# A change to a kernel

A Trainium2 kernel in raw Bass. Each change is traced through the code before it is run; then its result is given, and at the end why.

## The inputs

From the reference program:

~~~python
D_MODEL = 1024
BATCH = 1
SEQ = 512
DEPTH = 2
DEC_BATCH = 8
DEC_SEQ = 8
PAST_LEN = 4096
PAGE_SIZE = 128
D_MIX = D_MODEL
D_CONV = D_MIX // 4
CONV_WIDTH = 31
N_GDN_HEADS = 4
GDN_HEAD_DIM = D_MIX // (2 * N_GDN_HEADS)
D_GDN = N_GDN_HEADS * GDN_HEAD_DIM
GDN_CONV = 4
GDN_CHUNK = 64
D_LRU = D_MIX - D_CONV - D_GDN
N_LRU_BLOCKS = 4
LRU_BLOCK = D_LRU // N_LRU_BLOCKS
LRU_CONV = 4
LRU_C = 8.0
D_FF = 2816
N_EXPERTS = 8
TOP_K = 2
D_FF_EXPERT = 1408
MOE_BLOCK = 128
N_DENSE_LAYERS = (DEPTH + 1) // 2
N_MOE_LAYERS = DEPTH // 2
EPS = 1e-6
IN_SIZES = (D_CONV, D_CONV, 3 * D_GDN, D_GDN, N_GDN_HEADS, N_GDN_HEADS, D_LRU, D_LRU)
D_IN = sum(IN_SIZES)
kernel_name = 'hybrid_conv_gdn_rglru_adaln_step'
~~~

## The kernel

This version passes the check below. Parts that the changes do not touch are left out, as marked.

~~~python
from contextlib import ExitStack
import concourse.bass as bass
from concourse import mybir
F32 = mybir.dt.float32
U32 = mybir.dt.uint32
F32R = mybir.dt.float32r
ALU = mybir.AluOpType
ACT = mybir.ActivationFunctionType
AX_X = mybir.AxisListType.X
P = 128
L = 2
TP = 512
NB = 8
NS = 8
TS = NB * NS
T = TP + TS
HN = T // 2
HP = TP - HN
G9 = NB + 1
D = 1024
KD = D // P
M_ADA = 6 * KD
M_IN = 24
FF = 22
NE = 8
FE = 11
H = 4
WA = 31
WQ = 4
EPS = 1e-6
RING = 4
SLOT = FE * P
WK = KD * P
# ... lines 34 to 42 left out
ROUNDS = max(-(-min(T, 2 * T // (r + 1)) // CAPS[r]) for r in range(NE))
# ... lines 44 to 50 left out
CW = WQ - 1 + TP + NB * (WQ - 1 + NS)
# ... lines 52 to 57 left out
NCH = 5
C_ID, C_TRI, C_BTRI, C_BONE, C_BM, C_IOTA, C_LVL = 0, 128, 256, 320, 384, 392, 400
# ... lines 60 to 68 left out
    _n += _w
# ... lines 70 to 86 stand in the diff
        _f += _nf
        _t += _nt
LOG1P = [1.0 / (2 * i + 1) for i in range(9, 0, -1)]
def build(nc, io):
    ctx = ExitStack()
    with ctx:
        sb = lambda name, shape, dt=F32: ctx.enter_context(nc.sbuf_tensor(name, shape, dt))
# ... lines 94 to 96 left out
        ring_f = sb("ring", [P, RING3 * SLOT])
        RS = sb("RS", [P, T])
        EPSC = sb("EPSC", [P, 2])
        SQ = sb("SQ", [P, 2, T])
        CO = sb("CO", [P, C_END])
# ... lines 102 to 107 stand in the diff
        WAB = sb("WAB", [P, L, KD, 2 * H])
# ... lines 109 to 113 left out
        ABt = sb("ABt", [P, NCH, 2 * H])
        SM = sb("SM", [P, 16, NCH * H])
        LM = sb("LM", [P, L, 8, 2])
# ... lines 117 to 134 left out
        with ExitStack() as mixers:
            mixer_sb = lambda name, shape: mixers.enter_context(nc.sbuf_tensor(name, shape, F32))
            PJ = mixer_sb("PJ", [P, M_IN * CW])
            UA = mixer_sb("UA", [P, 2, CA])
            QC = mixer_sb("QC", [P, 12, T])
            XA = mixer_sb("XA", [P, 2, T])
            XL = mixer_sb("XL", [P, 2, T])
            SPR = mixer_sb("SPR", [P, H, P])
            SS = mixer_sb("SS", [P, NB, H, P])
            SC = mixer_sb("SC", [P, 2, NB, WA - 1])
# ... lines 145 to 151 stand in the diff
            HH, HL = split_sb("HH", [P, KD, T]), split_sb("HL", [P, KD, T])
# ... lines 153 to 160 left out
        RX = sb("RX", [P, RAW - RING, WK])
        UH, UL = sb("UH", [P, HIGHS, WK], F32R), sb("UL", [P, HIGHS, WK], F32R)
# ... lines 163 to 172 stand in the diff
        AF = hf[:, 0:2 * T].rearrange("p (b t) -> p b t", b=2)
# ... lines 174 to 189 left out
        ident, tri = CO[:, C_ID:C_ID + P], CO[:, C_TRI:C_TRI + P]
        btri, bone = CO[0:TS, C_BTRI:C_BTRI + TS], CO[0:TS, C_BONE:C_BONE + TS]
        bm, iota = CO[0:TS, C_BM:C_BM + NB], CO[:, C_IOTA:C_IOTA + NE]
# ... lines 193 to 208 stand in the diff
        S = {n: sem(n) for n in names}
# ... lines 210 to 215 stand in the diff
        L8 = [16 * len(range(s, F_ALL, RING)) for s in range(RING)] + [16 * len(range(s, B_FFN, RING3)) for s in range(RING3)] + [0]
        def wait_landed8(eng, rd, q):
            eng.wait_ge(landed8[q % RAW], rd * (16 * NE * NT // RAW) + (L8[q % RAW] + 16 * (q // RAW + 1)))
        free_m, free_s = [S["free_m0"], S["free_m1"]], [S["free_s0"], S["free_s1"]]
        block = ctx.enter_context(nc.Block())
        def slot_of(f0, s):
# ... lines 222 to 251 stand in the diff
                        sp.dma_start(pads, CO[:, 0:D].unsqueeze(1).broadcast_to([P, ROUNDS * TOT // P, D])).then_inc(S["xs_filled"], 16)
                stream(lambda j, s: io["w_out"][l, j * 4 + s], FILL["out", l], KD, 4)
# ... lines 254 to 258 left out
                if l % 2 == 0:
                    for hv in range(2):
                        for i in range(G3):
                            g = hv * G3 + i
                            src, w = (io["ffn_gu"][hv * 2 * FE + i], WK) if i < 2 * FE else (io["ffn_dn"][hv, i - 2 * FE], SLOT)
# ... lines 264 to 267 left out
                else:
# ... lines 269 to 272 left out
                    with sp.Fori(0, rounds) as rd:
                        for q in range(NE * NT):
# ... lines 275 to 282 left out
                            src = io["moe_gu"][expert[p], t] if t < 2 * FE else io["moe_dn"][expert[p], t - 2 * FE]
# ... lines 284 to 291 left out
        tg = lambda g: pair(wk(9 + g))
# ... lines 293 to 307 stand in the diff
                for a in range(2):
                    if 2 * c + a > 0:
                        pe.wait_ge(S["lru_t"], 4 * l + 2 * c + a)
                    mm(PB[5][:, 0:HN], WL[:, a, c, :], XL[:, c, 0:HN], start=True, stop=True)
# ... lines 312 to 317 stand in the diff
                    if r == 0:
                        pe.wait_ge(S["conv_a"], 2 * l + c + 1)
                        src = XA[:, c, :]
                    else:
                        pe.wait_ge(S["ln_sub"], 2 * (l + 1))
                        pe.wait_ge(S["ln_sq"], 2 * l + c + 1)
                        src = SQ[:, c, :]
                    mm(PB[5][:, 0:HN], ONES[:], src[:, 0:HN], start=(c == 0), stop=(c == 1))
                    end = mm(PB[6][:, 0:HN], ONES[:], src[:, HN:T], start=(c == 0), stop=(c == 1))
# ... lines 327 to 332 stand in the diff
            mm(PB[7][0:TS, 80:84], btri, g[0:TS, 16:20], start=True, stop=True)
            mm(PB[7][:, 84:100], ONES[:], g[:, 0:16], start=True, stop=True)
# ... lines 335 to 347 stand in the diff
            for hh in range(H):
                pe.wait_ge(S["l2_sq"], H * l + hh + 1)
                for n in range(NCH):
# ... lines 351 to 366 stand in the diff
# ... lines 367 to 395 left out
            for n in range(NCH):
# ... lines 397 to 424 left out
                z1 = sum(chunk(i)[2] for i in range(n + 1)) + len(LVL_ALL) * l
                pe.wait_ge(S["t_done"], 2 * z1)
# ... lines 427 to 438 stand in the diff
# ... lines 439 to 573 left out
        def moe_pe(pe, l):
# ... lines 575 to 577 left out
            pe.sem_inc(S["mw_used"], 1)
# ... lines 579 to 628 left out
            for n in range(NCH):
# ... lines 630 to 637 left out
                end.then_inc(S["cmb_pe"], 1)
        @block.tensor
        def _(pe):
# ... lines 641 to 647 stand in the diff
                    mm(PB[6][:, 0:HN], ONES[:], SQ[:, k % 2, HN:T], start=(k == 0), stop=(k == KD - 1)).then_inc(S["sq_used"], 1)
            def tile_mms(slot, b):
                for k in range(KD):
                    w = ring[:, slot, k * P:(k + 1) * P]
                    mm(PM[b][:, 0:HN], w, hT[:, k, 0:HN], start=(k == 0), stop=(k == KD - 1))
                    end = mm(PS[b][:, 0:HN], w, hT[:, k, HN:T], start=(k == 0), stop=(k == KD - 1))
                end.then_inc(S["w_used"], 1)
            def wait_free(b, count):
                pe.wait_ge(free_m[b], count)
                pe.wait_ge(free_s[b], count)
# ... lines 658 to 676 stand in the diff
                    rnd(j, False)
            for l in range(L):
                norm_sums(2 * l)
# ... lines 680 to 691 stand in the diff
# ... lines 692 to 696 left out
                end.then_inc(S["ab_pe"], 1)
# ... lines 698 to 703 stand in the diff
# ... lines 704 to 709 left out
                else:
# ... lines 711 to 717 stand in the diff
            for i in range(12):
                act.wait_ge(S["conv_q"], 12 * l + i + 1)
# ... lines 720 to 728 stand in the diff
                    bias = LM[:, l, 6 + a, c:c + 1]
                    fn(lw(a)[:, c, 0:HN], PB[5][:, 0:HN], ACT.Tanh, scale=0.5, bias=bias)
                    fn(lw(a)[:, c, HN:T], PB[6][:, 0:HN], ACT.Tanh, scale=0.5, bias=bias).then_inc(S["lru_t"], 1)
# ... lines 732 to 753 left out
# ... lines 754 to 774 stand in the diff
            for fr in free_m + free_s:
                act.wait_ge(fr, (TILE["z", l] + M_Z) // 2)
            fn(pj[:, ZT:ZT + H, SO - TP:CW], pj[:, ZT:ZT + H, SO - TP:CW], ACT.Silu).then_inc(S["silu_z"], 1)
# ... lines 778 to 803 left out
            def norm_root(u):
# ... lines 805 to 808 left out
# ... lines 809 to 815 stand in the diff
            exp_pairs(0)
            for n in range(NCH):
# ... lines 818 to 845 left out
                fn(hT[:, 2:2 + H, tok], b4(3, P, m), ACT.Copy).then_inc(S["o_copied"], 1)
                if n < 4:
                    act.wait_ge(S["st_pe"], 4 * l + n + 1)
# ... lines 849 to 855 stand in the diff
                act.wait_ge(S["w3_used"], last_use)
            act.activation(high, raw, ACT.Copy).then_inc(S["wh_ready"], 1)
# ... lines 858 to 992 left out
        def _(act):
            fn = act.activation
            def squares(q):
# ... lines 996 to 1002 stand in the diff
                    if KD * q + k >= 2:
                        act.wait_ge(S["sq_used"], KD * q + k - 1)
                    fn(SQ[:, k % 2, :], xT[:, k, :], ACT.Square).then_inc(S["sq_ready"], 1)
            def root(q):
                act.wait_ge(S["sq_used"], KD * (q + 1))
# ... lines 1008 to 1015 stand in the diff
                smp = row[:, SO:CW].rearrange("p (b c) -> p b c", c=WQ - 1 + NS)[:, :, WQ - 1:]
                fn(smp, pv_s(PS[b][:, HP:HN]), ACT.Copy).then_inc(free_s[b], 1)
            def modulate(q):
                l, w = q // 2, q % 2
                act.wait_ge(S["mod_done"], MOD_BATCH[q])
                for k in range(KD):
# ... lines 1022 to 1061 stand in the diff
                if l % 2 == 0:
# ... lines 1063 to 1067 left out
        def mixer_dve(dve, l, then, log1p_steps, modulation):
            t0 = TILE["in", l]
            for c in range(2):
                dve.wait_ge(free_s[c], t0 // 2 + 2)
                sv = lambda ap: ap.rearrange("p (b c) -> p b c", c=WQ - 1 + NS)[:, :, WQ - 1:]
                dve.scalar_tensor_tensor(UA[:, c, WA - 1:AO], pj[:, A_GATE + c, WQ - 1:SO], 1.0, pj[:, A_VAL + c, WQ - 1:SO], ALU.add, ALU.mult).then_inc(S["glu_ready"], 1)
# ... lines 1074 to 1080 stand in the diff
                    smp = src[:, so:].rearrange("p (b c) -> p b c", c=step)[:, :, k:k + NS]
# ... lines 1082 to 1115 left out
            b3 = lambda ap: ap.unsqueeze(1).broadcast_to([P, NCH, H])
# ... lines 1117 to 1124 stand in the diff
            dve.tensor_scalar(sm(2), sm(11), 0.5, 0.5, ALU.mult, ALU.add).then_inc(S["small_ready"], 1)
# ... lines 1126 to 1130 left out
                dve.scalar_tensor_tensor(XA[:, c, HN:T], PB[6][:, 0:HN], -1.0 / 256, XA[:, c, HN:T], ALU.mult, ALU.add).then_inc(S["ln_sub"], 1)
# ... lines 1132 to 1139 left out
            then(dve.tensor_tensor(sq, sq, ti, ALU.mult))
# ... lines 1141 to 1147 stand in the diff
            for c in range(2):
# ... lines 1149 to 1164 left out
            dve.sem_inc(S["ln_used"], 1)
# ... lines 1166 to 1171 left out
            dve.tensor_tensor(sm(7), sm(5), sm(4), ALU.subtract).then_inc(S["small_ready"], 1)
            dve.wait_ge(S["lru_scan"], 2 * (l + 1))
            dve.wait_ge(S["yc_sqrt"], 2 * (l + 1))
            then(dve.reciprocal(RS[:], RS[:]))
# ... lines 1176 to 1191 stand in the diff
            def decay_pairs(n):
# ... lines 1193 to 1229 left out
            for n in range(NCH):
                tok, m, levels = chunk(n)
                q = NCH * l + n
                col = lambda i, hh, rows=m: SM[0:rows, i, n * H + hh:n * H + hh + 1]
# ... lines 1234 to 1283 left out
                        dve.tensor_scalar(w4(7 + b % 2)[0:TS], w4(0)[0:TS], bm[:, b:b + 1], None, ALU.mult).then_inc(S["sm_mask"], 1)
# ... lines 1285 to 1290 left out
                dve.scalar_tensor_tensor(SS[:, b, hh, :], SS[:, b, hh, :], ELS[:, b, hh:hh + 1], b4(6 + b % 2)[:, hh, :], ALU.mult, ALU.add).then_inc(S["sm_upd"], 1)
# ... lines 1292 to 1299 left out
                dve.tensor_tensor(AL[:, pair, :], AF[:, pair % 2, :], f32(AH[:, pair, :]), ALU.subtract).then_inc(S["al_ready"], 1)
# ... lines 1301 to 1317 left out
                        dve.sem_inc(S["af_ready"], 1)
# ... lines 1319 to 1327 left out
                        dve.tensor_tensor(xm[:, TP:T], xm[:, TP:T], tmp, ALU.add).then_inc(S["x_ready"], 2)
        def moe_dve(dve, l, then):
# ... lines 1330 to 1342 left out
            dve.tensor_copy(ORD[:], EX[0:1, 6, :]).then_inc(S["nr_ready"], 1)
# ... lines 1344 to 1350 left out
            dve.scalar_tensor_tensor(NR[:], OV[0:1, 0:1], 1.0, OV[0:1, 1:2], ALU.add, ALU.add).then_inc(S["nr_ready"], 1)
# ... lines 1352 to 1367 left out
            dve.tensor_copy(ROWU[:], ROWF[:]).then_inc(S["nr_ready"], 1)
            rounds = dve.value_load(NR[0:1, 0:1], min_val=1, max_val=ROUNDS)
            dve.sem_inc(S["mw_low"], 1)
# ... lines 1371 to 1375 left out
                dve.tensor_tensor(UL[:, s, :], raw8(i % RAW), f32(UH[:, s, :]), ALU.subtract).then_inc(S["mw_low"], 1)
# ... lines 1377 to 1430 left out
            for n in range(NCH):
# ... lines 1432 to 1434 left out
# ... lines 1435 to 1441 stand in the diff
# ... lines 1442 to 1466 left out
            dve.tensor_tensor(G12[:, 0, :], MX[:, :, 1], MX[:, :, 0], ALU.subtract).then_inc(S["lam_abs"], 1)
# ... lines 1468 to 1479 left out
        def _(dve):
# ... lines 1481 to 1495 left out
# ... lines 1496 to 1505 stand in the diff
# ... lines 1506 to 1508 left out
                dve.sem_inc(S["mod_done"], 1)
# ... lines 1510 to 1526 left out
            def residual_at(l, b, m, g0):
# ... lines 1528 to 1532 left out
# ... lines 1533 to 1538 stand in the diff
            then(dve.memset(EPSC[:, 1:2], EPS * EPS * P))
# ... lines 1540 to 1546 left out
            dve.scalar_tensor_tensor(LM[:, :, 0, :], lam, -1.0, lam, ALU.mult, ALU.min).then_inc(S["lam_abs"], 1)
# ... lines 1548 to 1554 left out
            for l in range(L):
                norm_apply(2 * l)
                mixer_dve(dve, l, then, log1p_steps, modulation)
                f0 = FILL["out", l]
# ... lines 1559 to 1565 left out
                        dve.tensor_tensor(xm[:, TP:T], xm[:, TP:T], tmp, ALU.add).then_inc(S["x_ready"], 2)
# ... lines 1567 to 1574 left out
        def _(pool):
# ... lines 1576 to 1580 left out
            for l in range(L):
                if l > 0:
                    pool.wait_ge(S["out_states"], 16 * 7 * l)
# ... lines 1584 to 1597 stand in the diff
# ... lines 1598 to 1602 left out
                pool.sem_inc(S["pads_ready"], 1)
# ... lines 1604 to 1608 left out
                for i in range(14):
                    m = LRU_X + i if i < 2 else QKV + i - 2
                    pool.wait_ge(free_m[m % 2], (TILE["in", l] + m) // 2 + 1)
# ... lines 1612 to 1621 stand in the diff
                    rows = lambda ap: ap[0:m, :].unsqueeze(1).broadcast_to([m, H, m])
                    if n > 0:
# ... lines 1624 to 1630 stand in the diff
# ... lines 1631 to 1684 left out
    w_in = a["w_in"]
# ... lines 1686 to 1707 left out
        "w_ada": _tiles(np, a["w_ada"]).reshape(L * M_ADA, P, KD * P), "w_in": _tiles(np, w24).reshape(L, M_IN, P, KD * P),
# ... lines 1709 to 1718 left out
_OUT = {"y": (P, KD, T), "n_a": (L, P, 2, NB, WA - 1), "n_ap": (L, P, 2, WA - 1), "n_q": (L, P, 14, G9, WQ - 1),
        "n_l": (L, P, 2 * G9), "n_dp": (L, P, H, P), "n_d": (L, P, NB, H, P)}
def kernel(**inputs):
# ... lines 1722 to 1726 left out
    io = {k: nc.dram_tensor("in_" + k, v.shape, F32, kind="ExternalInput").ap() for k, v in arrays.items()}
    io.update({k: nc.dram_tensor("out_" + k, s, F32, kind="ExternalOutput").ap() for k, s in _OUT.items()})
# ... lines 1729 to 1741 left out
~~~

## The check

Each version is built for the chip and then run in the instruction-level simulator with its race detector on. The run must end, and the outputs must be finite and agree with the reference within bounds. A version can fail by a data race, a semaphore race, a deadlock, NaN or inf, wrong values, a read of memory that it has not written, or a refusal by the build. The simulator fills memory that was never written with NaN and refuses most reads of bytes that still belong to an earlier tile. The race detector takes semaphore waits and drains, with what follows from them, as order. Queue order serves between TensorE's matmuls and transposes, except in the row-tile case below; on another engine it does not order a compute instruction's write after an earlier compute instruction's read, whatever the distance. It also counts as data races, when nothing orders them, two engines on one PSUM bank and 32-partition quadrant, reads included; two matmuls from different row tiles of one tiling mode into one bank and quadrant; and two Pool instructions in which different Q7 cores both read or both write the same 16 partitions, the cores being counted from each operand's start partition. A wait on an engine's compute instruction covers its earlier compute instructions. Most reads of SBUF or PSUM bytes last written under another tensor's name are refused, padding included.

## Change 1, to the kernel above

~~~diff
--- before.py
+++ after.py
@@ -70,17 +70,19 @@
 PCOLS = _n
 M_Z = H
 M_CONV = M_IN - M_Z
-ADA_WITH, ADA_MID = (2, 1), (KD * 2, 0)
-ADA_FIRST = L * M_ADA - sum(ADA_WITH) * M_CONV - sum(ADA_MID)
-ADA_BATCH = (0, ADA_FIRST, ADA_FIRST + ADA_WITH[0] * M_CONV, L * M_ADA - ADA_WITH[1] * M_CONV, L * M_ADA)
+AG = 4
+ADA_WITH, ADA_MID = (2, 1), (5, 0)
+IN_ROUNDS = M_CONV // 4
+ADA_FIRST = L * M_ADA // AG - sum(ADA_WITH) * IN_ROUNDS - sum(ADA_MID)
+ADA_BATCH = (0, ADA_FIRST, ADA_FIRST + ADA_WITH[0] * IN_ROUNDS, L * M_ADA // AG - ADA_WITH[1] * IN_ROUNDS, L * M_ADA // AG)
 ADA0 = (ADA_BATCH[1], ADA_BATCH[3])
 IN_BATCH = (1, 3)
+ADA_AFTER = ((0, 2), (1,))
 MOD_BATCH = {0: 1, 1: 2, 2: 3, 3: 4}
 FILL, TILE = {}, {}
 _f = _t = 0
 for _l in range(L):
-    _stages = [("ada", ADA_FIRST, 0)] if _l == 0 else []
-    _stages += [("in", (1 + ADA_WITH[_l]) * M_CONV, M_CONV), ("z", M_Z, M_Z), ("mid", ADA_MID[_l], 0), ("out", KD, KD)]
+    _stages = [("in", M_CONV, M_CONV), ("z", M_Z, M_Z), ("out", KD, KD)]
     _stages += [("ffn", 0, 2 * G3)] if _l % 2 == 0 else []
     for _s, _nf, _nt in _stages:
         FILL[_s, _l], TILE[_s, _l] = _f, _t
@@ -102,6 +104,7 @@
         ONES = sb("ONES", [P, P])
         PA = sb("PA", [P, L, PCOLS])
         CT = sb("CT", [P, KD, G9])
+        CQ = sb("CQ", [P, KD, P // AG])
         MOD = sb("MOD", [P, L, M_ADA, G9])
         AM = sb("AM", [P, 2 * L, KD, G9])
         TMP = sb("TMP", [P, 2, TS])
@@ -145,7 +148,7 @@
             SCQ = mixer_sb("SCQ", [P, 14, NB, WQ - 1])
             NA = mixer_sb("NA", [P, 2, NB, WA - 1])
             NQ = mixer_sb("NQ", [P, 14, G9, WQ - 1])
-            MROW = mixer_sb("MROW", [G9, 2, P])
+            MROW = mixer_sb("MROW", [P, 2, P])
             WL = mixer_sb("WL", [P, 2, 2, P])
         with ExitStack() as dense:
             split_sb = lambda name, shape: dense.enter_context(nc.sbuf_tensor(name, shape, F32R))
@@ -163,10 +166,12 @@
         xs_d = nc.dram_tensor("moe_in", (ROUNDS * TOT, D), F32, kind="Internal").ap()
         ys_d = nc.dram_tensor("moe_out", (ROUNDS * TOT, D), F32, kind="Internal").ap()
         PB = [ctx.enter_context(nc.psum_tensor(f"PB{i}", [P, 512], F32)) for i in range(8)]
-        ROW = [PB[7 - b][0:G9, 0:P] for b in range(2)]
-        MID_ROW = [PB[2 * b][0:G9, 0:P] for b in range(2)]
+        ROW = [PB[7 - b][:, 0:P] for b in range(2)]
+        MID_ROW = [PB[2 - 2 * b][:, 0:P] for b in range(2)]
         PM, PS = [PB[0], PB[2]], [PB[1], PB[3]]
         pj = PJ[:, :].rearrange("p (m c) -> p m c", c=CW)
+        ada_buf = [SS[:].rearrange("p b h c -> p (b h c)").rearrange("p (s c) -> p s c", s=AG),
+                   QC[:].rearrange("p i t -> p (i t)")[:, 0:AG * WK].rearrange("p (s c) -> p s c", s=AG)]
         ring = ring_f[:, 0:RING * WK].rearrange("p (s c) -> p s c", s=RING)
         raw3 = lambda s, w: ring_f[:, s * SLOT:s * SLOT + w]
         hf = hT[:].rearrange("p k t -> p (k t)")
@@ -193,16 +198,16 @@
         lvl = lambda v, n: CO[0:n, C_LVL + v * P:C_LVL + v * P + n]
         par = lambda name, l, i=0, w=1: PA[:, l, PC[name][0] + i:PC[name][0] + i + w]
         pv_s = lambda ap: ap.rearrange("p (b s) -> p b s", s=NS)
-        names = """ab_gates ab_pe af_ready ah_ready al_ready bc_pe c_act cmb_pe cmb_ready cnt_pe
+        names = """ada_used ada_in0 ada_in1 ss_in ab_gates ab_pe af_ready ah_ready al_ready bc_pe c_act cmb_pe cmb_ready cnt_pe
             consts conv_a conv_l conv_q dd_exp dd_min dd_ready diag_ready dve_own eg_ready f_ready fg_ready free_m0 free_m1
             free_s0 free_s1 gc_pe gelu_ready glu_ready h_main h_mul h_small
             hh_ready hl_ready ht_pe htk_ready in_small kq_pe ks_copied ks_pe ks_tr kt_pe l2_pe l2_sq
-            l2_sqrt lam_abs lg_copied lg_pe lg_rows ln_done ln_mean ln_sq ln_sub ln_sum ln_used lru_g_pe
+            lam_abs lg_copied lg_pe lg_rows ln_done ln_mean ln_sq ln_sub ln_sum ln_used lru_g_pe
             lru_new lru_scan lru_sqrt lru_t lru_tz mat_pe ma_high ma_low ma_ready me_second me_silu me_sum me_up
-            mk_ready mod_done mod_pe moe_done mw_high mw_low mw_used new_states nr_ready
+            mk_ready mod_done mod_pe mw_high mw_low mw_used nr_ready
             o_copied o_pe on_pe on_scaled on_sq on_sqrt ones_ready out_done out_states p_copied p_pe pads_ready
             pool_own q_silu qg_ready r_ready rk_ready row_out rs_sqrt silu_z
-            sm_mask sm_pe sm_upd small_exp small_exp2 small_ready small_tanh sp_exp sp_zero sq_ready sq_used
+            sm_mask sm_pe sm_upd small_exp small_exp2 small_ready sp_exp sq_ready sq_used
             st_done st_pe states_in t_done t_pe tr_evac um_ready vn_copied vn_pe vt_pe w3_used
             w_used wh_ready wl_ready x_ready xg_high xg_in xg_pe xg_ready xs_in xs_filled y_ready ya_ready yb_ready yc_pe yc_ready yc_sq yc_sqrt
             ye_ready ye_stored""".split()
@@ -210,6 +215,7 @@
         landed = [sem(f"landed{i}") for i in range(RING)]
         landed3 = [sem(f"landed3_{i}") for i in range(RING3)]
         fb = [sem(f"bank_free{i}") for i in range(4)]
+        ada_in = [S["ada_in0"], S["ada_in1"]]
         landed8 = landed + landed3 + [sem("landed8_7")]
         back = [sem(f"back{n}") for n in range(NCH)]
         F_ALL = FILL["out", L - 1] + KD
@@ -222,30 +228,51 @@
             return (f0 + s) % RING
         def wait_landed(eng, f0, s, j):
             eng.wait_ge(landed[(f0 + s) % RING], (j + ((f0 + s) // RING + 1)) * 16)
+        X_DONE = {1: 2 * KD, 2: 6 * KD, 3: 8 * KD}
+        def wait_ada(eng, g, j, step):
+            if isinstance(j, int) and g < ADA_FIRST:
+                eng.wait_ge(ada_in[g % 2], 16 * AG * (g // 2 + 1))
+            else:
+                eng.wait_ge(ada_in[0], j * (16 * AG * step) + 16 * AG * (g + 1 - ADA_FIRST // 2))
         @block.sync
         def _(sp):
             first = (("consts", CO), ("params", PA), ("cT", CT), ("x", xT), ("wab", WAB), ("fnorm", FN), ("rw", RW), ("rb", RB))
             for name, dst in first:
                 sp.dma_start(dst[:], io[name]).then_inc(S["consts"], 16)
-            def stream(src, f0, nf, rnd, guard=True):
+            def w_load(src, f0, s, used):
+                if used is not None:
+                    sp.wait_ge(S["w_used"], used)
+                sp.dma_start(ring[:, slot_of(f0, s), :], src).then_inc(landed[slot_of(f0, s)], 16)
+            def stream(src, f0, nf, rnd):
                 with sp.Fori(0, nf // rnd) as j:
                     for s in range(rnd):
-                        if guard:
-                            sp.wait_ge(S["w_used"], j * rnd + (f0 + s - RING + 1))
-                        sp.dma_start(ring[:, slot_of(f0, s), :], src(j, s)).then_inc(landed[slot_of(f0, s)], 16)
+                        w_load(src(j, s), f0, s, j * rnd + (f0 + s - RING + 1))
+            def ada_load(tile0, buf, used):
+                if used is not None:
+                    sp.wait_ge(S["ada_used"], used)
+                for i in range(AG):
+                    sp.dma_start(ada_buf[buf][:, i, :], io["w_ada"][tile0 + i]).then_inc(ada_in[buf], 16)
             for l in range(L):
+                f0 = FILL["in", l]
                 if l == 0:
-                    stream(lambda j, s: io["w_ada"][s], 0, RING, RING, guard=False)
-                    stream(lambda j, s: io["w_ada"][j * RING + (RING + s)], RING, ADA_FIRST - RING, RING)
-                na = ADA_WITH[l]
-                def source(j, s):
-                    if s % (na + 1) == na:
-                        return io["w_in"][l, j * 4 + s // (na + 1)]
-                    return io["w_ada"][j * (4 * na) + (ADA0[l] + s // (na + 1) * na + s % (na + 1))]
-                stream(source, FILL["in", l], (na + 1) * M_CONV, 4 * (na + 1))
-                stream(lambda j, s: io["w_in"][l, M_CONV + s], FILL["z", l], M_Z, M_Z)
-                if ADA_MID[l]:
-                    stream(lambda j, s: io["w_ada"][j * 4 + (ADA_BATCH[2] + s)], FILL["mid", l], ADA_MID[l], 4)
+                    for g in range(ADA_FIRST):
+                        ada_load(g * AG, g % 2, g - 1 if g > 1 else None)
+                        if g % 2 == 1:
+                            for i in (g - 1, g):
+                                w_load(io["w_in"][0, i], 0, i, None)
+                else:
+                    for i in range(RING):
+                        w_load(io["w_in"][l, i], f0, i, f0 + i - RING + 1)
+                    sp.wait_ge(S["x_ready"], X_DONE[2 * l])
+                    sp.wait_ge(S["out_states"], 16 * 7 * l)
+                with sp.Fori(0, IN_ROUNDS) as j:
+                    for s in range(4):
+                        if s in ADA_AFTER[l]:
+                            i = ADA_AFTER[l].index(s)
+                            ada_load(j * (AG * ADA_WITH[l]) + AG * (ADA0[l] + i), 0, j * ADA_WITH[l] + (ADA0[l] + i))
+                        w_load(io["w_in"][l, j * 4 + (RING + s)], f0, RING + s, j * 4 + (f0 + s + 1))
+                for i in range(ADA_MID[l]):
+                    ada_load(AG * (ADA_BATCH[2] + i), 0, ADA_BATCH[2] + i)
                 if l == 0:
                     for dram in (xs_d, ys_d):
                         pads = dram.rearrange("(a p) d -> p a d", p=P)
@@ -293,15 +320,32 @@
         inv_t = lambda hh: tg(hh // 2)[:, 0, hh % 2, :]
         inv_tt = lambda hh: tg(hh // 2)[:, 1, hh % 2, :]
         LVL_ALL = [(n, v) for n in range(NCH) for v in range(chunk(n)[2])]
-        def ada_mms(pe, slot, b, row=None):
+        quads = ident.rearrange("p (q c) -> p q c", q=AG)[:, :, 0:G9]
+        def ada_mms(pe, buf, row):
             for k in range(KD):
-                end = pe.matmul((row or ROW)[b], CT[:, k, :], ring[:, slot, k * P:(k + 1) * P], start=(k == 0), stop=(k == KD - 1))
-            end.then_inc(S["w_used"], 1)
+                for i in range(AG):
+                    rows = slice(i * P // AG, (i + 1) * P // AG)
+                    end = pe.matmul(row[rows, :], CQ[:, k, :], ada_buf[buf][:, i, k * P:(k + 1) * P], start=(k == 0), stop=(k == KD - 1),
+                                    skip_group_check=True, tile_position=(0, i * P // AG))
+            end.then_inc(S["ada_used"], 1)
         def ada_turn(pe, b, done, col):
             pe.wait_ge(S["row_out"], done)
-            pe.matmul(PB[4][:, col], MROW[:, b, :], ident[0:G9, 0:G9], start=True, stop=True).then_inc(S["mod_pe"], 1)
+            pe.matmul(PB[4][:, col].rearrange("p (q c) -> p q c", q=AG), MROW[:, b, :], quads, start=True, stop=True).then_inc(S["mod_pe"], 1)
         def mixer_pe(pe, l, z_tile):
             mm = pe.matmul
+            def mid_turn(i):
+                if 0 <= i < ADA_MID[l]:
+                    g = ADA_BATCH[2] + i
+                    ada_turn(pe, g % 2, g + 1, slice(i * AG * G9, (i + 1) * AG * G9))
+            def mid(i):
+                mid_turn(i - 1)
+                if i < ADA_MID[l]:
+                    g = ADA_BATCH[2] + i
+                    if i == 0:
+                        pe.wait_ge(S["mod_done"], IN_BATCH[l] + 1)
+                    pe.wait_ge(free_m[(i + 1) % 2], (TILE["z", l] + i + 1) // 2)
+                    wait_ada(pe, g, 0, 0)
+                    ada_mms(pe, 0, MID_ROW[i % 2])
             pe.wait_ge(S["conv_l"], 2 * (l + 1))
             pe.wait_ge(S["in_small"], 16 * 8 * (l + 1))
             for c in range(2):
@@ -312,6 +356,7 @@
                     mm(PB[6][:, 0:HN], WL[:, a, c, :], XL[:, c, HN:T], start=True, stop=True).then_inc(S["lru_g_pe"], 1)
                 if c == 0:
                     z_tile(0)
+                    mid(0)
             pe.wait_ge(S["lru_t"], 4 * (l + 1))
             for r in range(2):
                 for c in range(2):
@@ -327,6 +372,7 @@
                 end.then_inc(S["ln_sum"], 1)
                 if r == 0:
                     z_tile(1)
+                    mid(1)
             pe.wait_ge(S["small_ready"], 4 * l + 2)
             g = SM[:, 3, :]
             mm(PB[7][:, 64:80], tri, g[:, 0:16], start=True, stop=True)
@@ -335,13 +381,16 @@
             mm(PB[7][0:TS, 100:104], bone, g[0:TS, 16:20], start=True, stop=True)
             mm(PB[7][:, 104:136], ONES[0:TS, :], GSEL[:].rearrange("p b h -> p (b h)"), start=True, stop=True).then_inc(S["gc_pe"], 1)
             z_tile(2)
+            mid(2)
             z_tile(3)
+            mid(3)
             pe.wait_ge(S["ln_mean"], 2 * (l + 1))
             for c in range(2):
                 pe.wait_ge(S["yc_sq"], 2 * l + c + 1)
                 mm(PB[5][:, 0:HN], ONES[:], SQ[:, c, 0:HN], start=(c == 0), stop=(c == 1))
                 end = mm(PB[6][:, 0:HN], ONES[:], SQ[:, c, HN:T], start=(c == 0), stop=(c == 1))
             end.then_inc(S["yc_pe"], 1)
+            mid(4)
             for b in range(2):
                 pe.wait_ge(free_m[b], (TILE["z", l] + M_Z) // 2)
                 pe.wait_ge(free_s[b], (TILE["z", l] + M_Z) // 2)
@@ -351,16 +400,8 @@
                     tok, m, _ = chunk(n)
                     end = mm(PB[1][0:m, n * H + hh:n * H + hh + 1], SQ[:, hh % 2, tok], ONES[:, 0:1], start=True, stop=True)
                 end.then_inc(S["l2_pe"], 1)
-            for i in range(ADA_MID[l]):
-                if i == 0:
-                    pe.wait_ge(S["mod_done"], IN_BATCH[l] + 1)
-                wait_landed(pe, FILL["mid", l], i, 0)
-                ada_mms(pe, slot_of(FILL["mid", l], i), i % 2, MID_ROW)
-                if i > 0:
-                    ada_turn(pe, (i - 1) % 2, ADA_BATCH[2] + i, slice((i - 1) * G9, i * G9))
-                if i == ADA_MID[l] - 1:
-                    ada_turn(pe, i % 2, ADA_BATCH[2] + i + 1, slice(i * G9, (i + 1) * G9))
-            pe.wait_ge(S["l2_sqrt"], 2 * (l + 1))
+            mid_turn(ADA_MID[l] - 1)
+            pe.wait_ge(S["small_exp2"], 6 * l + 2)
             pe.wait_ge(S["yc_sqrt"], 2 * (l + 1))
             pe.wait_ge(S["q_silu"], 12 * (l + 1))
             b4 = lambda i, rows=P, w=P: PB[i][0:rows, 0:H * w].rearrange("p (h c) -> p h c", h=H)
@@ -427,12 +468,12 @@
                 pe.wait_ge(S["dd_ready"], q + 1)
                 if n < 4:
                     if n == 0:
-                        pe.wait_ge(S["sp_zero"], l + 1)
+                        pe.wait_ge(S["rk_ready"], 2 * (l + 1))
                     for hh in range(H):
                         end = mm(b4(1, m)[:, hh, :], kT(hh), SPR[:, hh, :], start=True, stop=True)
                     end.then_inc(S["ks_pe"], 1)
                 else:
-                    pe.wait_ge(S["states_in"], 16 * 5 * (l + 1))
+                    pe.wait_ge(S["ss_in"], 32 * (l + 1))
                     for hh in range(H):
                         if hh == 2:
                             norm_sum(0)
@@ -641,7 +682,7 @@
             mm = pe.matmul
             def norm_sums(q):
                 if q == 0:
-                    pe.wait_ge(S["ones_ready"], 2)
+                    pe.wait_ge(S["ones_ready"], 3)
                 for k in range(KD):
                     pe.wait_ge(S["sq_ready"], KD * q + k + 1)
                     mm(PB[5][:, 0:HN], ONES[:], SQ[:, k % 2, 0:HN], start=(k == 0), stop=(k == KD - 1))
@@ -658,19 +699,20 @@
             def gemm(l, stage, nt):
                 f0, t0 = FILL[stage, l], TILE[stage, l]
                 na = ADA_WITH[l] if stage == "in" else 0
-                per = 1 + na
+                after = ADA_AFTER[l] if stage == "in" else ()
                 def rnd(j, peeled):
                     for s in range(4):
-                        for i in range(na):
-                            wait_landed(pe, f0, per * s + i, j * per)
-                            ada_mms(pe, slot_of(f0, per * s + i), (na * s + i) % 2)
-                        wait_landed(pe, f0, per * s + na, j * per)
+                        wait_landed(pe, f0, s, j)
                         if not (peeled and t0 + s < 2):
                             wait_free(s % 2, j * 2 + (t0 + s) // 2)
-                        tile_mms(slot_of(f0, per * s + na), s % 2)
-                        for i in range(na):
-                            n = na * s + i
-                            ada_turn(pe, n % 2, j * (4 * na) + (ADA0[l] + n + 1), bass.ds(j * (4 * na * G9) + n * G9, G9))
+                        tile_mms(slot_of(f0, s), s % 2)
+                        if s in after:
+                            i = after.index(s)
+                            wait_ada(pe, ADA0[l] + i, j, na)
+                            ada_mms(pe, 0, ROW[(s // 2) % 2])
+                        elif s - 1 in after:
+                            i = after.index(s - 1)
+                            ada_turn(pe, ((s - 1) // 2) % 2, j * na + (ADA0[l] + i + 1), bass.ds(j * (na * AG * G9) + i * AG * G9, AG * G9))
                 if t0 == 0:
                     rnd(0, True)
                 with pe.Fori(1 if t0 == 0 else 0, nt // 4) as j:
@@ -680,12 +722,12 @@
                 if l == 0:
                     pe.wait_ge(S["c_act"], 1)
                     pe.wait_ge(S["rs_sqrt"], 2)
-                    for i in range(ADA_FIRST):
-                        wait_landed(pe, 0, i, 0)
-                        ada_mms(pe, i % RING, i % 2)
-                        if i > 0:
-                            ada_turn(pe, (i - 1) % 2, i, slice((i - 1) * G9, i * G9))
-                    ada_turn(pe, i % 2, i + 1, slice(i * G9, (i + 1) * G9))
+                    for g in range(ADA_FIRST):
+                        wait_ada(pe, g, 0, 0)
+                        ada_mms(pe, g % 2, ROW[g % 2])
+                        if g > 0:
+                            ada_turn(pe, (g - 1) % 2, g, slice((g - 1) * AG * G9, g * AG * G9))
+                    ada_turn(pe, g % 2, g + 1, slice(g * AG * G9, (g + 1) * AG * G9))
                 pe.wait_ge(S["h_main"], KD * (2 * l + 1))
                 pe.wait_ge(S["h_small"], 2 * l + 1)
                 gemm(l, "in", M_CONV)
@@ -698,6 +740,8 @@
                 def z_tile(i):
                     wait_landed(pe, FILL["z", l], i, 0)
                     wait_free(i % 2, (TILE["z", l] + i) // 2)
+                    if 0 < i <= ADA_MID[l]:
+                        pe.wait_ge(S["row_out"], ADA_BATCH[2] + i)
                     tile_mms(slot_of(FILL["z", l], i), i % 2)
                 mixer_pe(pe, l, z_tile)
                 pe.wait_ge(S["ya_ready"], 2 * (l + 1))
@@ -711,7 +755,7 @@
                     router_pe(pe, l)
                     moe_pe(pe, l)
             norm_sums(2 * L)
-        def mixer_act(act, l, z_out, row_out):
+        def mixer_act(act, l, z_out, mid_row):
             fn = act.activation
             for fr in free_m + free_s:
                 act.wait_ge(fr, TILE["z", l] // 2)
@@ -720,9 +764,9 @@
                 fn(QC[:, i, :], QC[:, i, :], ACT.Silu).then_inc(S["q_silu"], 1)
             act.wait_ge(S["ab_gates"], l + 1)
             fn(SM[:, 1, :], SM[:, 0, :], ACT.Exp).then_inc(S["small_exp"], 1)
-            fn(SM[:, 11, :].rearrange("p (n h) -> p n h", h=H), ABt[:, :, 0:H], ACT.Tanh, scale=0.5).then_inc(S["small_tanh"], 1)
-            fn(SM[:, 12, 0:H], par("a_log", l, 0, H), ACT.Exp).then_inc(S["small_tanh"], 1)
-            act.wait_ge(S["new_states"], l + 1)
+            fn(SM[:, 11, :].rearrange("p (n h) -> p n h", h=H), ABt[:, :, 0:H], ACT.Tanh, scale=0.5).then_inc(S["small_exp"], 1)
+            fn(SM[:, 12, 0:H], par("a_log", l, 0, H), ACT.Exp).then_inc(S["small_exp"], 1)
+            act.wait_ge(S["pads_ready"], 2 * (l + 1))
             for c in range(2):
                 for a in range(2):
                     act.wait_ge(S["lru_g_pe"], 4 * l + 2 * c + a + 1)
@@ -754,21 +798,20 @@
             act.wait_ge(S["ln_used"], l + 1)
             fn(RS[:, 0:HN], PB[5][:, 0:HN], ACT.Sqrt, scale=1.0 / 256, bias=EPSC[:, 0:1]).then_inc(S["yc_sqrt"], 1)
             fn(RS[:, HN:T], PB[6][:, 0:HN], ACT.Sqrt, scale=1.0 / 256, bias=EPSC[:, 0:1]).then_inc(S["yc_sqrt"], 1)
+            mid_row(4)
             for hh in range(H):
                 act.wait_ge(S["q_silu"], 12 * l + H + hh + 1)
                 if hh >= 2:
                     act.wait_ge(S["l2_pe"], H * l + hh - 1)
                 fn(SQ[:, hh % 2, :], QC[:, H + hh, :], ACT.Square).then_inc(S["l2_sq"], 1)
             act.wait_ge(S["l2_pe"], H * (l + 1))
-            fn(SM[:, 13, 0:16], PB[1][:, 0:16], ACT.Sqrt, bias=EPSC[:, 0:1]).then_inc(S["l2_sqrt"], 1)
-            fn(SM[0:TS, 13, 16:20], PB[1][0:TS, 16:20], ACT.Sqrt, bias=EPSC[0:TS, 0:1]).then_inc(S["l2_sqrt"], 1)
+            fn(SM[:, 13, 0:16], PB[1][:, 0:16], ACT.Sqrt, bias=EPSC[:, 0:1]).then_inc(S["small_exp2"], 1)
+            fn(SM[0:TS, 13, 16:20], PB[1][0:TS, 16:20], ACT.Sqrt, bias=EPSC[0:TS, 0:1]).then_inc(S["small_exp2"], 1)
             act.wait_ge(S["small_ready"], 4 * l + 3)
             fn(SM[:, 6, :], SM[:, 4, :], ACT.Exp).then_inc(S["small_exp2"], 1)
             fn(SM[:, 8, :], SM[:, 7, :], ACT.Exp).then_inc(S["small_exp2"], 1)
             fn(SM[:, 9, :], SM[:, 5, :], ACT.Exp).then_inc(S["small_exp2"], 1)
             fn(ELS[:], ELS[:], ACT.Exp).then_inc(S["small_exp2"], 1)
-            for i in range(ADA_MID[l]):
-                row_out(i % 2, FILL["mid", l] + i + 1, MID_ROW)
             for c in range(2):
                 act.wait_ge(S["ln_done"], 2 * l + c + 1)
                 fn(hT[:, c, :], XA[:, c, :], ACT.Silu, scale=par("ln_a_g", l, c), bias=par("ln_a_b", l, c)).then_inc(S["ya_ready"], 1)
@@ -809,7 +852,7 @@
                 else:
                     act.wait_ge(S["yc_ready"], 2 * (l + 1))
                 fn(root, bank[:, 0:w], ACT.Sqrt, scale=1.0 / P, bias=EPSC[:, 1:2]).then_inc(S["on_sqrt"], 1)
-            act.wait_ge(S["rk_ready"], l + 1)
+            act.wait_ge(S["rk_ready"], 2 * l + 1)
             exp_decay(0)
             scaled(0, 1, w4(1), 2, S["vt_pe"])
             scaled(0, 0, w4(0), 8, S["kt_pe"])
@@ -849,7 +892,6 @@
                     scaled(n + 1, 0, w4(0), 8, S["kt_pe"])
             norm_squares(4)
             norm_root(4)
-        X_DONE = {1: 2 * KD, 2: 6 * KD, 3: 8 * KD}
         def split_high(act, raw, high, s, g, last_use):
             act.wait_ge(landed3[s], g[1])
             if last_use is not None:
@@ -996,7 +1038,7 @@
                 if q == 0:
                     act.wait_ge(S["consts"], 8 * 16)
                 elif q == 2 * L:
-                    act.wait_ge(S["moe_done"], 1)
+                    act.wait_ge(S["cmb_ready"], NCH)
                 for k in range(KD):
                     if 0 < q < 2 * L:
                         act.wait_ge(S["x_ready"], X_DONE[q] - 2 * (KD - 1 - k))
@@ -1008,8 +1050,8 @@
                 fn(RS[:, 0:HN], PB[5][:, 0:HN], ACT.Sqrt, scale=1.0 / D, bias=EPSC[:, 0:1]).then_inc(S["rs_sqrt"], 1)
                 fn(RS[:, HN:T], PB[6][:, 0:HN], ACT.Sqrt, scale=1.0 / D, bias=EPSC[:, 0:1]).then_inc(S["rs_sqrt"], 1)
             def row_out(b, used, row=None):
-                act.wait_ge(S["w_used"], used)
-                fn(MROW[:, b, :], (row or ROW)[b], ACT.Copy).then_inc(S["row_out"], 1)
+                act.wait_ge(S["ada_used"], used)
+                fn(MROW[:, b, :], row or ROW[b], ACT.Copy).then_inc(S["row_out"], 1)
             def tile_out(row, b):
                 fn(row[:, WQ - 1:WQ - 1 + HN], PM[b][:, 0:HN], ACT.Copy).then_inc(free_m[b], 1)
                 fn(row[:, WQ - 1 + HN:SO], PS[b][:, 0:HP], ACT.Copy)
@@ -1022,40 +1064,44 @@
                     act.wait_ge(S["h_mul"], KD * q + k + 1)
                     fn(hT[:, k, 0:TP], hT[:, k, 0:TP], ACT.Identity, scale=AM[:, q, k, 0:1], bias=MOD[:, l, 3 * KD * w + k, 0:1]).then_inc(S["h_main"], 1)
             act.wait_ge(S["consts"], 8 * 16)
-            act.wait_ge(S["ones_ready"], 2)
-            fn(CT[:], CT[:], ACT.Silu).then_inc(S["c_act"], 1)
+            act.wait_ge(S["ones_ready"], 3)
+            fn(CQ[:, :, 0:G9], CT[:], ACT.Silu).then_inc(S["c_act"], 1)
             act.wait_ge(S["lam_abs"], 1)
             fn(LM[:, :, 1, :], LM[:, :, 0, :], ACT.Exp).then_inc(S["sp_exp"], 1)
             for l in range(L):
                 squares(2 * l)
                 root(2 * l)
                 if l == 0:
-                    for i in range(ADA_FIRST):
-                        row_out(i % 2, i + 1)
+                    for g in range(ADA_FIRST):
+                        row_out(g % 2, g + 1)
                 modulate(2 * l)
                 f0 = FILL["in", l]
-                act.wait_ge(S["pads_ready"], l + 1)
+                act.wait_ge(S["pads_ready"], 2 * l + 1)
                 na = ADA_WITH[l]
-                per = na + 1
+                def rows_after(s, j):
+                    if s in ADA_AFTER[l]:
+                        row_out((s // 2) % 2, j * na + (ADA0[l] + ADA_AFTER[l].index(s) + 1))
                 for s in range(4):
-                    for i in range(na):
-                        row_out((na * s + i) % 2, f0 + per * s + i + 1)
-                    act.wait_ge(S["w_used"], f0 + per * (s + 1))
+                    act.wait_ge(S["w_used"], f0 + s + 1)
                     func = ACT.Copy if s < 2 else ACT.Tanh
                     smp = pj[:, s, SO:CW].rearrange("p (b c) -> p b c", c=WQ - 1 + NS)[:, :, WQ - 1:]
                     fn(pj[:, s, WQ - 1:WQ - 1 + HN], PM[s % 2][:, 0:HN], func, scale=0.5).then_inc(free_m[s % 2], 1)
                     fn(pj[:, s, WQ - 1 + HN:SO], PS[s % 2][:, 0:HP], func, scale=0.5)
                     fn(smp, pv_s(PS[s % 2][:, HP:HN]), func, scale=0.5).then_inc(free_s[s % 2], 1)
-                with act.Fori(1, M_CONV // RING) as j:
-                    for s in range(RING):
-                        for i in range(na):
-                            row_out((na * s + i) % 2, j * (4 * per) + (f0 + per * s + i + 1))
-                        act.wait_ge(S["w_used"], j * (4 * per) + (f0 + per * (s + 1)))
-                        tile_out(PJ[:, bass.ds((j * RING + s) * CW, CW)], s % 2)
+                    rows_after(s, 0)
+                with act.Fori(1, IN_ROUNDS) as j:
+                    for s in range(4):
+                        act.wait_ge(S["w_used"], j * 4 + (f0 + s + 1))
+                        tile_out(PJ[:, bass.ds((j * 4 + s) * CW, CW)], s % 2)
+                        rows_after(s, j)
                 def z_out(i):
                     act.wait_ge(S["w_used"], FILL["z", l] + i + 1)
                     tile_out(PJ[:, (ZT + i) * CW:(ZT + i + 1) * CW], i % 2)
-                mixer_act(act, l, z_out, row_out)
+                    mid_row(i)
+                def mid_row(i):
+                    if i < ADA_MID[l]:
+                        row_out((ADA_BATCH[2] + i) % 2, ADA_BATCH[2] + i + 1, MID_ROW[i % 2])
+                mixer_act(act, l, z_out, mid_row)
                 squares(2 * l + 1)
                 root(2 * l + 1)
                 modulate(2 * l + 1)
@@ -1074,7 +1120,7 @@
                 us = UA[:, c, AO:CA].rearrange("p (b c) -> p b c", c=WA - 1 + NS)[:, :, WA - 1:]
                 dve.scalar_tensor_tensor(us, sv(pj[:, A_GATE + c, SO:CW]), 1.0, sv(pj[:, A_VAL + c, SO:CW]), ALU.add, ALU.mult).then_inc(S["glu_ready"], 1)
             dve.wait_ge(S["glu_ready"], 4 * (l + 1))
-            dve.wait_ge(S["pads_ready"], l + 1)
+            dve.wait_ge(S["pads_ready"], 2 * l + 1)
             def conv(dst, src, so, width, w, bias, last_sem):
                 step = width - 1 + NS
                 for k in range(width):
@@ -1117,8 +1163,7 @@
             then(dve.tensor_tensor(v3(10), ABt[:, :, H:2 * H], b3(par("dt_bias", l, 0, H)), ALU.add))
             dve.scalar_tensor_tensor(sm(0), sm(10), -1.0, sm(10), ALU.mult, ALU.min).then_inc(S["ab_gates"], 1)
             then(dve.tensor_scalar(sm(10), sm(10), 0.0, None, ALU.max))
-            dve.wait_ge(S["small_exp"], l + 1)
-            dve.wait_ge(S["small_tanh"], 2 * (l + 1))
+            dve.wait_ge(S["small_exp"], 3 * (l + 1))
             log1p_steps(sm(3), sm(1), sm(13), sm(14), sm(10))
             then(dve.tensor_tensor(v3(3), v3(3), b3(SM[:, 12, 0:H]), ALU.mult))
             then(dve.tensor_scalar(sm(3), sm(3), -1.0, None, ALU.mult))
@@ -1141,7 +1186,7 @@
             a0 = tz[:, :, TP:T].rearrange("p c (b s) -> p c b s", s=NS)[:, :, :, 0]
             b0 = sq[:, :, TP:T].rearrange("p c (b s) -> p c b s", s=NS)[:, :, :, 0]
             t0_ = SN[:, 0:2 * NB].rearrange("p (c b) -> p c b", c=2)
-            dve.wait_ge(S["states_in"], 16 * 5 * (l + 1))
+            dve.wait_ge(S["states_in"], 16 * 3 * (l + 1))
             then(dve.tensor_tensor(t0_, a0, ST[:].rearrange("p (c b) -> p c b", c=2), ALU.mult))
             then(dve.tensor_tensor(b0, b0, t0_, ALU.add))
             then(dve.memset(a0, 0.0))
@@ -1176,16 +1221,16 @@
             for c in range(2):
                 dve.scalar_tensor_tensor(hT[:, 6 + c, :], hs[:, c, :], par("lru_norm", l, c), RS[:], ALU.mult, ALU.mult).then_inc(S["yc_ready"], 1)
             dve.wait_ge(S["yc_ready"], 2 * (l + 1))
-            dve.wait_ge(S["small_exp2"], 4 * (l + 1))
+            dve.wait_ge(S["small_exp2"], 6 * (l + 1))
             dve.scalar_tensor_tensor(sm(15), sm(2), -1.0, sm(6), ALU.mult, ALU.mult).then_inc(S["small_ready"], 1)
-            dve.wait_ge(S["l2_sqrt"], 2 * (l + 1))
-            dve.wait_ge(S["small_exp2"], 4 * (l + 1))
+            dve.wait_ge(S["small_exp2"], 6 * l + 2)
+            dve.wait_ge(S["small_exp2"], 6 * (l + 1))
             then(dve.reciprocal(sm(13), sm(13)))
             then(dve.tensor_tensor(sm(8), sm(8), sm(13), ALU.mult))
             then(dve.tensor_tensor(sm(14), sm(2), sm(13), ALU.mult))
             dve.tensor_tensor(sm(15), sm(15), sm(13), ALU.mult).then_inc(S["rk_ready"], 1)
-            dve.wait_ge(S["rk_ready"], l + 1)
-            dve.memset(SPR[:], 0.0).then_inc(S["sp_zero"], 1)
+            dve.wait_ge(S["rk_ready"], 2 * l + 1)
+            dve.memset(SPR[:], 0.0).then_inc(S["rk_ready"], 1)
             if ADA_MID[l]:
                 modulation(2)
             b4 = lambda i, rows=P, w=P: PB[i][0:rows, 0:H * w].rearrange("p (h c) -> p h c", h=H)
@@ -1435,7 +1480,7 @@
                 if n > 0:
                     combined(dve, l, then, n - 1)
             combined(dve, l, then, NCH - 1)
-            dve.sem_inc(S["moe_done"], 1)
+            dve.sem_inc(S["cmb_ready"], 1)
         def combined(dve, l, then, n):
             dve.wait_ge(S["cmb_pe"], n + 1)
             banks = [PB[2 * (n % 2) + c][:, :].rearrange("p (k t) -> p k t", k=4) for c in range(2)]
@@ -1496,10 +1541,11 @@
             def modulation(b):
                 dve.wait_ge(S["mod_pe"], ADA_BATCH[b + 1])
                 for l in range(L):
-                    lo, hi = max(ADA_BATCH[b], l * M_ADA), min(ADA_BATCH[b + 1], (l + 1) * M_ADA)
+                    first, last = AG * ADA_BATCH[b], AG * ADA_BATCH[b + 1]
+                    lo, hi = max(first, l * M_ADA), min(last, (l + 1) * M_ADA)
                     if lo < hi:
                         w = hi - lo
-                        tiles = PB[4][:, (lo - ADA_BATCH[b]) * G9:(hi - ADA_BATCH[b]) * G9].rearrange("p (m g) -> p m g", g=G9)
+                        tiles = PB[4][:, (lo - first) * G9:(hi - first) * G9].rearrange("p (m g) -> p m g", g=G9)
                         lo -= l * M_ADA
                         then(dve.tensor_tensor(MOD[:, l, lo:lo + w], tiles, par("b_ada", l, lo, w).unsqueeze(2).broadcast_to([P, w, G9]), ALU.add))
                 for q in [q for q in range(2 * L) if MOD_BATCH[q] == b + 1]:
@@ -1533,6 +1579,7 @@
                 dve.tensor_tensor(pv_s(tmp), pv_s(PS[b][:, HP:HN]), gm[:, 1:G9].unsqueeze(2).broadcast_to([P, NB, NS]), ALU.mult).then_inc(free_s[b], 1)
                 return xm, tmp
             dve.memset(ONES[:], 1.0).then_inc(S["ones_ready"], 1)
+            dve.memset(CQ[:], 0.0).then_inc(S["ones_ready"], 1)
             dve.memset(SM[:], 0.0).then_inc(S["ones_ready"], 1)
             then(dve.memset(ABt[:], 0.0))
             then(dve.memset(EPSC[:, 0:1], EPS))
@@ -1584,14 +1631,12 @@
                     pool.wait_ge(S["x_ready"], X_DONE[2 * l])
                 for dst, nm in ((SC[:], "st_a"), (SCQ[:], "st_q"), (ST[:], "st_l")):
                     pool.dma_start(dst, io[nm][l]).then_inc(S["states_in"], 16)
-                for h2 in range(2):
-                    pool.dma_start(SS[:, 4 * h2:4 * h2 + 4], io["st_d"][l, :, 4 * h2:4 * h2 + 4]).then_inc(S["states_in"], 16)
                 then(pool.memset(WL[:], 0.0))
                 for a, nm in enumerate(("lru_w_a", "lru_w_i")):
                     for b in range(4):
                         o = 64 * (b % 2)
                         pool.dma_start(WL[o:o + 64, a, b // 2, o:o + 64], io[nm][l, b]).then_inc(S["in_small"], 16)
-                pool.wait_ge(S["states_in"], 16 * 5 * (l + 1))
+                pool.wait_ge(S["states_in"], 16 * 3 * (l + 1))
                 pads = pj[:, :, SO:CW].rearrange("p m (b c) -> p m b c", c=WQ - 1 + NS)[:, :, :, 0:WQ - 1]
                 then(pool.memset(pj[:, :, 0:WQ - 1], 0.0))
                 then(pool.memset(pads, 0.0))
@@ -1612,10 +1657,13 @@
                     pool.wait_ge(free_s[m % 2], (TILE["in", l] + m) // 2 + 1)
                     then(pool.tensor_copy(NQ[:, i, 0, :], pj[:, m, TP:SO]))
                     then(pool.tensor_copy(NQ[:, i, 1:G9, :], pj[:, m, SO:CW].rearrange("p (b c) -> p b c", c=WQ - 1 + NS)[:, :, NS:]))
-                pool.sem_inc(S["new_states"], 1)
+                pool.sem_inc(S["pads_ready"], 1)
                 pool.dma_start(io["n_q"][l], NQ[:]).then_inc(S["out_states"], 16)
                 pool.wait_ge(S["lru_new"], l + 1)
                 pool.dma_start(io["n_l"][l], SN[:]).then_inc(S["out_states"], 16)
+                pool.wait_ge(S["ada_used"], ADA_BATCH[3 + l])
+                for h2 in range(2):
+                    pool.dma_start(SS[:, 4 * h2:4 * h2 + 4], io["st_d"][l, :, 4 * h2:4 * h2 + 4]).then_inc(S["ss_in"], 16)
                 def diagonals(n):
                     m = chunk(n)[1]
                     col = lambda i: SM[0:m, i, n * H:(n + 1) * H].unsqueeze(2).broadcast_to([m, H, m])
@@ -1624,7 +1672,7 @@
                         pool.wait_ge(S["mat_pe"], NCH * l + n)
                     then(pool.tensor_tensor(diag_g[0:m, :, 0:m], rows(tri if n < 4 else btri), col(3), ALU.mult))
                     pool.tensor_tensor(diag_b[0:m, :, 0:m], rows(ident[:, 0:m]), col(14), ALU.mult).then_inc(S["diag_ready"], 1)
-                pool.wait_ge(S["rk_ready"], l + 1)
+                pool.wait_ge(S["rk_ready"], 2 * l + 1)
                 diagonals(0)
                 for n in range(NCH):
                     tok, m, _ = chunk(n)
~~~

### Trace

1. Hunks in order.
- Constants: `AG = 4`, `IN_ROUNDS`, new `ADA_*`, and `FILL`/`TILE` without ada stages.
- Buffers: `CQ` [P,8,32]; `MROW` [P,2,P]; `ROW`/`MID_ROW` on 128 partitions; `ada_buf` = `SS` and part of `QC`.
- Semaphores: `ada_used`, `ada_in0/1` and `ss_in` are new; `l2_sqrt`, `moe_done`, `new_states`, `small_tanh` and `sp_zero` go.
- SP: ada loads leave the ring.
- PE: column-tiled `ada_mms`, a quad `ada_turn`, mid groups among the z tiles.
- ACT: `row_out`, `mid_row`, merged `small_exp`, `small_exp2`, `pads_ready`; final `squares` waits on `cmb_ready`.
- DVE: merged `rk_ready`, `cmb_ready`, new `modulation` offsets, `CQ` memset.
- Pool: the SS load moves late.

2. Constants. IN_ROUNDS = 20//4 = 5. ADA_FIRST = 24-15-5 = 4, so `ADA_BATCH` = (0,4,14,19,24), or tiles 0,16,56,76,96. Norm 0 needs tiles 0..15 (batch 0); norm 1 needs 24..39 (batch 1); norm 2 needs 48..63 (batches 1 and 2); norm 3 needs 72..87 (done at batch 3). The widest batch takes 40*9 = 360 columns of `PB[4]`, inside 512.

3. Ring loads. Layer 0 places tiles 0..3, then the Fori loads `j * 4 + (RING + s)`: 4..7 at j=0, 12..15 at j=2, 20..23 at j=4, which includes z. The guard `j * 4 + (f0 + s + 1)` is the use of the tile four earlier in the same slot. ACT's `f0 + s + 1` agrees, since ada no longer counts in `w_used`.

4. Can an ada load overwrite a group in use? Group 2 waits for `ada_used` 1 and group 3 for 2. Group 4+2j+i waits for exactly 4+2j+i; mid groups wait for 14..18. Buffer 0 has therefore been released each time. For PE, group 14 needs 64*(15-2) = 832; buffer 0 has by then received groups 0, 2 and 4..14, which is 13 loads of 64. Group 3 needs 128 on `ada_in1`. Only one group is in flight per semaphore.

5. Are the borrowed bytes safe? SS holds 8*4*128 = 4096 elements, exactly AG*WK, all written under its own name. QC holds 6912, of which 4096 are used. The DVE convolution writes QC only after `free_s`, which follows ACT and later PE tile matmuls. In layer 1 SP waits for `x_ready` 48 and `out_states` 112 before touching SS. Pool's SS load waits for `ada_used` 19 or 24; PE waits `ss_in` 32(l+1).

6. Column tiles. Stationary `CQ[:, k, :]` has 32 columns, output partitions 32i..32i+31 and position (0,32i). The Trainium skill's PSUM page says `first_mm` clears the bank only in the quadrants written, so interleaving four groups by quadrant keeps each sum. They share one row tile, so the row-tile collision does not arise. CQ's columns 9..31 are zero from the memset, and ACT's Silu waits `ones_ready` 3. `MROW` is thus finite, and `quads` selects row 32q+c into column 9q+c.

7. MROW and ROW reuse. Group 2's copy into `MROW[0]` waits `ada_used` 3, and PE issued `turn(0)` before those matmuls. `turn(0)` itself waited for `row_out` 1, so group 2 may rewrite PB7. In gemm the indices agree: s=0 uses 0, s=2 uses 1; layer 1's s=1 uses 0 throughout.

8. Mid groups against z tiles. mid(0) writes PB2 after `free_m[1]` 10. z_tile(1) takes PB2 after `row_out` 15. mid(1) writes PB0 after `free_m[0]` 11, meaning z tile 0 is out; z_tile(2) waits 16. mid(2) needs `free_m[1]` 11, z_tile(3) needs 17, mid(3) needs `free_m[0]` 12, mid(4) needs `free_m[1]` 12. Chunk work comes after `mid_turn(4)`, which waits 19. No bank is rewritten before its copy.

9. Could mid(0)'s earlier wait for `mod_done` 2 hang? DVE's place for that modulation is left out, as are most z_out call positions. No cycle can be shown from the printed lines.

10. Merged counters. `small_exp`: three ACT increments per layer, wait 3(l+1). `small_exp2`: two square roots, then four exponentials; waits 6l+2 and 6(l+1). `rk_ready`: 2l+1 for the products, 2(l+1) for the SPR memset. `pads_ready`: 2l+1, then 2(l+1). Each has one incrementing engine in order and matches its printed waits.

11. The last merge. Formerly `dve.sem_inc(S["moe_done"], 1)` ran after `combined(dve, l, then, NCH - 1)`, and ACT waited for 1 before squaring the final `xT`. Now the increment goes to `cmb_ready`, a name that already existed, and ACT waits `act.wait_ge(S["cmb_ready"], NCH)`, that is 5. Does the fifth increment follow combined(4)? That needs exactly four earlier increments, or five each placed after its combined chunk.

12. The producers of `cmb_ready` are left out. The printed frame is: DVE runs a short body for each n in 0..4, then `combined(n - 1)`; PE has a matching loop over five chunks ending in `cmb_pe`, for which `combined` waits n+1. A ready signal that feeds PE once per chunk fires five times, at n = 0..4, and the fifth comes before combined(3) and combined(4). The added `sem_inc` would then be the sixth, and the wait at 5 would not include it.

13. Does anything else hold ACT? In `squares(2 * L)` the `x_ready` wait applies only for `0 < q < 2 * L`, so q=4 skips it. `sq_used` orders only the SQ buffer. ACT could thus read `xT[:, k, :]` with Square while DVE still adds chunks 3 and 4. No printed edge orders the two.

14. Remaining places. `states_in` is now three DMAs and 48(l+1), matching its printed waits. CQ adds 1 KiB per partition; MROW keeps its width. Neither shows a fault.

15. Weighing. Ada streaming, the riskiest in size, closes by `ada_used` and `row_out`. The fault expected is the final norm's wait: `cmb_ready` at NCH is most likely reached by the per-chunk signals, before DVE's last writes of `xT`. That would be reported as an unordered read and write. Doubt remains because the producing lines are left out; a hang from mid(0) is a lesser possibility.

Verdict before the run: it fails with a data race (chance of passing: 17 in 100).

### Result

The version passed the check. It also gave the right result on a Trainium2 chip.

## Why change 1 passed

A near version failed with a data race:

~~~text
PsumBankConflict: PSUM bank conflict (core 0): Activation READ(PB7) and the earlier PE WRITE(PB7) both use PSUM bank 7, partitions 0-31, and nothing orders them: the earlier instruction is PE instruction #61 and engine Activation is only synchronized with PE instructions through #48.
Prior Instruction I-2812 :  PE Matmult out=[dt.float32@PB7_set+384:[[512, 32], [1, 128]]] in=[dt.float32@QC_set+384:[[6912, 128], [1, 128]], dt.float32@CQ_set+96:[[256, 128], [1, 32]]] start_tensor_calc=False stop_tensor_calc=False tile_size=(128, 32) tile_position=(0, 0) 
[cut]
~~~

From that version to this one (the hunks that bear on the fault; 2 others are left out):

~~~diff
--- before.py
+++ after.py
@@ -167,5 +167,6 @@
         ys_d = nc.dram_tensor("moe_out", (ROUNDS * TOT, D), F32, kind="Internal").ap()
         PB = [ctx.enter_context(nc.psum_tensor(f"PB{i}", [P, 512], F32)) for i in range(8)]
-        ROW = [PB[7][:, (2 + b) * P:(3 + b) * P] for b in range(2)]
+        ROW = [PB[7 - b][:, 0:P] for b in range(2)]
+        MID_ROW = [PB[2 - 2 * b][:, 0:P] for b in range(2)]
         PM, PS = [PB[0], PB[2]], [PB[1], PB[3]]
         pj = PJ[:, :].rearrange("p (m c) -> p m c", c=CW)
@@ -321,9 +322,9 @@
         LVL_ALL = [(n, v) for n in range(NCH) for v in range(chunk(n)[2])]
         quads = ident.rearrange("p (q c) -> p q c", q=AG)[:, :, 0:G9]
-        def ada_mms(pe, buf, b):
+        def ada_mms(pe, buf, row):
             for k in range(KD):
                 for i in range(AG):
                     rows = slice(i * P // AG, (i + 1) * P // AG)
-                    end = pe.matmul(ROW[b][rows, :], CQ[:, k, :], ada_buf[buf][:, i, k * P:(k + 1) * P], start=(k == 0), stop=(k == KD - 1),
+                    end = pe.matmul(row[rows, :], CQ[:, k, :], ada_buf[buf][:, i, k * P:(k + 1) * P], start=(k == 0), stop=(k == KD - 1),
                                     skip_group_check=True, tile_position=(0, i * P // AG))
             end.then_inc(S["ada_used"], 1)
@@ -343,6 +344,7 @@
                     if i == 0:
                         pe.wait_ge(S["mod_done"], IN_BATCH[l] + 1)
+                    pe.wait_ge(free_m[(i + 1) % 2], (TILE["z", l] + i + 1) // 2)
                     wait_ada(pe, g, 0, 0)
-                    ada_mms(pe, 0, g % 2)
+                    ada_mms(pe, 0, MID_ROW[i % 2])
             pe.wait_ge(S["conv_l"], 2 * (l + 1))
             pe.wait_ge(S["in_small"], 16 * 8 * (l + 1))
@@ -723,5 +725,5 @@
                     for g in range(ADA_FIRST):
                         wait_ada(pe, g, 0, 0)
-                        ada_mms(pe, g % 2, g % 2)
+                        ada_mms(pe, g % 2, ROW[g % 2])
                         if g > 0:
                             ada_turn(pe, (g - 1) % 2, g, slice((g - 1) * AG * G9, g * AG * G9))
@@ -739,4 +741,6 @@
                     wait_landed(pe, FILL["z", l], i, 0)
                     wait_free(i % 2, (TILE["z", l] + i) // 2)
+                    if 0 < i <= ADA_MID[l]:
+                        pe.wait_ge(S["row_out"], ADA_BATCH[2] + i)
                     tile_mms(slot_of(FILL["z", l], i), i % 2)
                 mixer_pe(pe, l, z_tile)
@@ -1097,5 +1101,5 @@
                 def mid_row(i):
                     if i < ADA_MID[l]:
-                        row_out((ADA_BATCH[2] + i) % 2, ADA_BATCH[2] + i + 1)
+                        row_out((ADA_BATCH[2] + i) % 2, ADA_BATCH[2] + i + 1, MID_ROW[i % 2])
                 mixer_act(act, l, z_out, mid_row)
                 squares(2 * l + 1)
~~~

The riskiest place is the overlap of two ada groups. Among the first four groups, PE issues the matmuls of group g before `ada_turn` waits for `row_out` of group g-1, so ACT copies one row while PE writes the next. `ROW = [PB[7 - b][:, 0:P] for b in range(2)]` puts the two in PB7 and PB6. Group 2 returns to PB7 only after `turn(0)` has waited for `row_out` 1.

In the near version both rows lay in PB7, at columns 256 and 384. The message fits group 1: weights from `QC`, `PB7_set+384`, k=3, partitions 0-31. PE #61 is the thirteenth matmul after #48. The first 48 are 16 norm sums and the 32 matmuls of group 0, which `ada_used` 1 covers. ACT's read is likely group 0's copy. The rule is on the skill page and in the message: TensorE writing and ScalarE reading one bank and quadrant at once collide, even in disjoint columns.

The mid groups alternate PB2 and PB0, away from the decay sums in PB7. The `free_m` wait admits mid(i) only after the tile in that bank is copied out, and z_tile(i), for i from 1 to 3, waits for `row_out` 14+i.

The trace in hindsight. The forecast was wrong. Steps 12 and 13 assumed that five `cmb_ready` signals precede `combined(3)`, and step 15 called the count "most likely reached by the per-chunk signals". No printed line counts those signals. What is printed is an increment placed after `combined(dve, l, then, NCH - 1)` and a wait for `NCH`, which agree if four come earlier. The pass gives no support to the race, and a suspicion open either way did not justify a low chance.

Step 7 reached the right lines but asked only about reuse: of `MROW[0]` and PB7 by group 2, and of the rows in gemm. It left out the overlap of group 0's copy with group 1's matmuls, which the PB7/PB6 split makes safe. The printed order `ada_mms` of g, then `ada_turn` of g-1, showed that overlap. Step 8's counts hold (10, 15, 11, 16, 11, 17, 12, 12), and its copy-before-rewrite conclusion is right. The hang left open in step 9 did not occur.

To carry over. When a change lets PE start one group while ACT still copies the previous one out, check that the two lie in different PSUM banks (or quadrants), not just different columns, and that each bank's next writer waits for the copy.
